# A change to a kernel

A Trainium2 kernel in Tile. Each change is traced through the code before it is run; then its result is given, and at the end why.

## The inputs

From the reference program:

~~~python
D_MODEL = 1024
BATCH = 1
SEQ = 2048
DEPTH = 2
GRID_W = 64
CTX_LEN = 256
D_MIX = D_MODEL
W_F = D_MIX // 4
W_ATT = D_MIX // 4
W_CONV = D_MIX // 4
W_POOL = D_MIX // 4
HEAD_DIM = 64
N_HEADS = W_ATT // HEAD_DIM
N_KV_HEADS = N_HEADS // 2
GQA = N_HEADS // N_KV_HEADS
KV_DIM = N_KV_HEADS * HEAD_DIM
ATT_SCALE = HEAD_DIM ** -0.5
ROPE_FREQS = HEAD_DIM // 4
ROPE_THETA = 10000.0
Q_BLOCK = 128
F_HEADS = 4
F_DIM = W_F // F_HEADS
CONV_W = 3
POOL_WINDOWS = (2, 4, 8, 16)
POOL_DIM = W_POOL // len(POOL_WINDOWS)
EPS = 1e-6
SPLIT_WIDTHS = (W_ATT, KV_DIM, KV_DIM, W_ATT, W_F, W_F, W_CONV, W_CONV, W_CONV, W_CONV, W_POOL, W_POOL)
D_IN = sum(SPLIT_WIDTHS)
kernel_name = "hymba_style_parallel_hybrid_dit"
_drawn_inputs = setup_inputs
def setup_inputs(seed: int = 0) -> dict:
    key = jax.random.key(seed)
    ks = jax.random.split(key, 20)
    f32 = jnp.float32
    nrm = lambda k, shape: jax.random.normal(k, shape, f32)
    return {
        "x": nrm(ks[0], (BATCH, SEQ, D_MODEL)),
        "c": nrm(ks[1], (BATCH, D_MODEL)),
        "ctx": nrm(ks[2], (BATCH, CTX_LEN, D_MODEL)),
        "c_ctx": nrm(ks[3], (D_MODEL,)),
        "w_mod": nrm(ks[4], (DEPTH, D_MODEL, 3 * D_MODEL)) * (0.5 * D_MODEL ** -0.5),
        "b_mod": nrm(ks[5], (DEPTH, 3 * D_MODEL)) * 0.02,
        "norm_g": 1.0 + 0.05 * nrm(ks[6], (DEPTH, D_MODEL)),
        "w_in": nrm(ks[7], (DEPTH, D_MODEL, D_IN)) * D_MODEL ** -0.5,
        "q_gain": 1.0 + 0.05 * nrm(ks[8], (DEPTH, HEAD_DIM)),
        "k_gain": 1.0 + 0.05 * nrm(ks[9], (DEPTH, HEAD_DIM)),
        "w_fourier": nrm(ks[10], (DEPTH, W_F, W_F)) * W_F ** -0.5,
        "conv_w": nrm(ks[11], (DEPTH, CONV_W, W_CONV)) * CONV_W ** -0.5,
        "conv_b": nrm(ks[12], (DEPTH, W_CONV)) * 0.02,
        "pool_w": nrm(ks[13], (DEPTH, len(POOL_WINDOWS), POOL_DIM, POOL_DIM)) * POOL_DIM ** -0.5,
        "pool_scale": 1.0 + 0.1 * nrm(ks[14], (DEPTH, W_POOL)),
        "w_out": nrm(ks[15], (DEPTH, D_MIX, D_MODEL)) * D_MIX ** -0.5,
    }
def setup_inputs(seed=0):
    import zlib
    import numpy as np
    out = dict(_drawn_inputs(seed))
    spreads = {}
    factors = {'ctx': 8.0,
     'c_ctx': 8.0,
     'b_mod': 2.788,
     'q_gain': 8.0,
     'k_gain': 8.0,
     'conv_b': 8.0,
     'pool_scale': 4.677}
    for name, (base, spread) in spreads.items():
        noise = np.random.default_rng([zlib.crc32(name.encode()), seed]).standard_normal(out[name].shape)
        drawn = base * np.exp(spread * noise) if base else spread * noise
        out[name] = __import__('jax').numpy.asarray(drawn.astype(out[name].dtype))
    for name, factor in factors.items():
        out[name] = (out[name] * factor).astype(out[name].dtype)
    return out
~~~

## The kernel

This version passes the check below. Parts that the changes do not touch are left out, as marked.

~~~python
import math
from contextlib import ExitStack
import numpy as np
import concourse.bass as bass
import concourse.tile as tile
from concourse import bass_isa, mybir
from concourse._compat import with_exitstack
F32 = mybir.dt.float32
F32R = mybir.dt.float32r
F16 = mybir.dt.float16
BF16 = mybir.dt.bfloat16
ACTF = mybir.ActivationFunctionType
# ... lines 13 to 17 left out
D = 1024
KC = 8
NCTX = 256
SEQ = 2048
G = NCTX + SEQ
EPS = 1e-6
BLK = [(0, 256)] + [(256 + 512 * i, 512) for i in range(4)]
Q0, K0, V0, ZA, UF, ZF, BC, CC, HC, ZC, UP, ZP = 0, 2, 3, 4, 6, 8, 10, 12, 14, 16, 18, 20
MO_F, MO_C, MO_P, MO_A = 0, 2, 4, 6
Z_F, Z_A, Z_C, Z_P = 0, 2, 4, 6
MIX_ROWS = [0, 1, 4, 5, 6, 7, 2, 3]
R_C, R_L, L_ROWS = 0, 16, 42
R_G, R_BM, R_CW, R_CB, R_PS = 0, 8, 32, 38, 40
# ... lines 31 to 34 left out
TINY = 1e-30
SMALL = 1e-17
@with_exitstack
def hybrid_kernel(ctx: ExitStack, tc: tile.TileContext, T, out):
    nc = tc.nc
    PE, ACT, DVE, POOL, SP = nc.tensor, nc.scalar, nc.vector, nc.gpsimd, nc.sync
# ... lines 41 to 45 left out
    wsp_p = pool("wsp", 6)
    mod_p = pool("mod", 2)
    sm = pool("sm", 3)
# ... lines 49 to 56 left out
    st_bank, mx_bank, pv_bank, fl_bank = (ring(t) for t in ("st", "mx", "pv", "fl"))
    tok_bank, aux_bank, gate_bank = ring("st", "pv"), ring("mx", "fl"), ring("st", "fl")
    def big(shape, dt, name):
        return slot.tile(shape, dt, tag="s", name=name)
    def wst(shape, dt, name):
        return wst_p.tile(shape, dt, tag="wst", name=name)
    mixd = tc.dram_tile([8, 128, G], F32, name="mixd")
    zd = tc.dram_tile([8, 128, G], F32, name="zd")
    qd = tc.dram_tile([18, 128, 4, 192], F16, name="qd")
    kd = tc.dram_tile([18, 128, 256], F16, name="kd")
    vd = tc.dram_tile([18, 128, 128], F32, name="vd")
    ud = tc.dram_tile([2, 18, 128, 128], F32, name="ud")
    xd = tc.dram_tile([G, D], F32, name="xd")
    id32 = const.tile([128, 128], F32, name="id32")
    SP.dma_start(out=id32, in_=T["k_id"])
    nvec = R_L + DEPTH * L_ROWS
    vrow = big([nvec, 128], F32, "vrow")
    SP.dma_start(out=vrow, in_=T["vecs"])
    id16 = const.tile([128, 128], F16, name="id16")
    DVE.tensor_copy(out=id16, in_=id32)
# ... lines 77 to 84 left out
    PE.transpose(out=pst[:, 0:nvec], in_=vrow, identity=id32[0:nvec, 0:nvec])
    DVE.tensor_copy(out=vec, in_=pst[:, 0:nvec])
# ... lines 87 to 89 left out
    ACT.copy(out=sc[:, :, 0:2], in_=sc32)
    DVE.tensor_tensor(out=sc[:, :, 2:4], in0=sc32, in1=sc[:, :, 0:2].bitcast(F32), op=ALU.subtract)
    gain = const.tile([128, DEPTH, 4, 64], F32, name="gain")
    edge = const.tile([128, 2, 16], F32, name="edge")
    invw = const.tile([128, 2], F32, name="invw")
    cd = const.tile([128, 2, 128], F32, name="cd")
    def col(L, r, n=1):
        o = R_L + L * L_ROWS + r
        return vec[:, o:o + n]
    def absmax(src, name="am"):
        mx = sm.tile([128, 1], F32, tag="mx", name="mx")
        DVE.tensor_reduce(out=mx, in_=src, axis=AX.X, op=ALU.max, apply_absolute_value=True)
        am = sm.tile([128, 1], F32, tag="am", name=name)
        POOL.partition_all_reduce(am, mx, 128, RED.absmax)
        return am
    def root(sumsq):
        q = sm.tile([128, 1], F32, tag="am", name="q")
        POOL.partition_all_reduce(q, sumsq, 128, RED.max)
# ... lines 108 to 115 stand in the diff
        return s, inv
    def split_scaled(src, s, hi, lo):
        ACT.activation(out=hi, in_=src, func=ACTF.Copy, scale=s)
        DVE.scalar_tensor_tensor(out=lo, in0=src, scalar=s, in1=hi, op0=ALU.mult, op1=ALU.subtract)
    modT = {}
    def modulate(L, c, bank, tp, wide=256):
        if L not in modT:
            modT[L] = mod_p.tile([128, 24, 2], F32, tag="modT", name="modT")
        o = bank()
        late = []
        def product(k, f, hi, lo):
            a = slice(f, f + wide)
            PE.matmul(out=o[0:4, a], lhsT=sc[:, k, :], rhs=hi, start=(k == 0 and f == 0), stop=False, skip_group_check=True)
            PE.matmul(out=o[0:2, a], lhsT=sc[:, k, 0:2], rhs=lo, start=False, stop=(k == KC - 1), skip_group_check=True)
        for i in range(KC // 2):
            w = (big if wide == 512 else wst)([128, 2, 512], F32, "wm")
            SP.dma_start(out=w, in_=T["w_mod"][L, c, i].rearrange("p (k f) -> p k f", k=2))
            for j in range(2):
                k = 2 * i + j
                for f in range(0, 512, wide):
                    a = slice(f, f + wide)
                    hi = tp.tile([128, wide], F32R, tag="hi", name="wmh")
                    ACT.copy(out=hi, in_=w[:, j, a])
                    lo = tp.tile([128, wide], F32R, tag="lo", name="wml")
                    DVE.tensor_tensor(out=lo, in0=w[:, j, a], in1=hi.bitcast(F32), op=ALU.subtract)
                    if late:
                        product(*late.pop())
# ... lines 143 to 149 stand in the diff
            PE.transpose(out=pt[:, j, :], in_=row[:, j * 128:(j + 1) * 128], identity=id32[0:4, 0:4])
        m = modT[L][:, 4 * c:4 * c + 4, :]
        DVE.tensor_tensor(out=m, in0=pt[:, :, 0:2], in1=col(L, R_BM + 4 * c, 4).unsqueeze(2).to_broadcast([128, 4, 2]), op=ALU.add)
        DVE.tensor_tensor(out=m, in0=pt[:, :, 2:4], in1=m, op=ALU.add)
    aff = {}
    def affine(L):
        m = modT[L]
        ab = mod_p.tile([128, 2, KC, 2], F32, tag="ab", name="ab")
        t = sm.tile([128, KC, 2], F32, tag="abt", name="abt")
        DVE.scalar_tensor_tensor(out=ab[:, 0], in0=m[:, 8:16, :], scalar=1.0,
                                 in1=col(L, R_G, 8).unsqueeze(2).to_broadcast([128, KC, 2]), op0=ALU.add, op1=ALU.mult)
        u = sm.tile([128, KC, 2], F32, tag="abu", name="abu")
        DVE.scalar_tensor_tensor(out=t, in0=ab[:, 0], scalar=-1.0, in1=ab[:, 0], op0=ALU.mult, op1=ALU.max)
        DVE.scalar_tensor_tensor(out=u, in0=m[:, 0:8, :], scalar=-1.0, in1=m[:, 0:8, :], op0=ALU.mult, op1=ALU.max)
        DVE.scalar_tensor_tensor(out=t, in0=t, scalar=32.0, in1=u, op0=ALU.mult, op1=ALU.add)
        am = absmax(t.rearrange("p k s -> p (k s)"))
        inv = mod_p.tile([128, 1], F32, tag="invh", name="invh")
        DVE.tensor_scalar(out=inv, in0=am, scalar1=TINY, scalar2=2.0 ** -14, op0=ALU.max, op1=ALU.mult)
        s = sm.tile([128, 1], F32, tag="sh", name="sh")
        DVE.reciprocal(s, inv)
        DVE.tensor_scalar(out=ab[:, 0], in0=ab[:, 0], scalar1=s, scalar2=None, op0=ALU.mult)
        DVE.tensor_scalar(out=ab[:, 1], in0=m[:, 0:8, :], scalar1=s, scalar2=None, op0=ALU.mult)
        aff[L] = (ab, inv)
    hT = {}
    def alloc_h(b):
        n = BLK[b][1]
        per = 2048 // n
        hT[b] = [[big([128, per, n], F16, f"h{b}{part}{i}") for i in range(KC // per)] for part in range(2)]
    def h_ap(b, part, k, t0, n, nk=1):
        per = 2048 // BLK[b][1]
        t = hT[b][part][k // per]
        return t[:, k % per, t0:t0 + n] if nk == 1 else t[:, k % per:k % per + nk, t0:t0 + n]
    def rms_scale(ss, n, count, tag):
        ms = sm.tile([128, 8], F32, tag=tag, name=tag)[:, 0:n]
# ... lines 184 to 221 stand in the diff
        ps = bank()[:, 0:n]
        for k in range(KC):
            for i, (wp, hp) in enumerate(PASSES):
                PE.matmul(out=ps, lhsT=w[:, wp, k, :], rhs=h_ap(b, hp, k, 0, n),
                          start=(k == 0 and i == 0), stop=(k == KC - 1 and i == 2))
            if k % 2:
                yield n
        return ps
    def tok_major(w, b):
        nt = BLK[b][1] // 128
        ps = tok_bank()[:, 0:nt * 128].rearrange("p (t f) -> p t f", f=128)
        for t in range(nt):
            for k in range(KC):
                for i, (wp, hp) in enumerate(PASSES):
                    PE.matmul(out=ps[:, t, :], lhsT=h_ap(b, hp, k, t * 128, 128), rhs=w[:, wp, k, :],
                              start=(k == 0 and i == 0), stop=(k == KC - 1 and i == 2))
        return ps
    stat = {}
    def track(L, o, spare):
        c = stat[L][1]
        ACT.activation(out=spare, in_=o, func=ACTF.Square, accum_out=stat[L][0][:, c:c + 1])
# ... lines 243 to 249 stand in the diff
        POOL.memset(zms, 0.0)
        vms = mod_p.tile([128, 8], F32, tag="vms", name="vms")
        POOL.memset(vms, 0.0)
        stat[L] = [mxs, 0, zms, 0, vms]
        def buf(name):
            return tp.tile([128, 512], F32, tag="s", name=name)
        def fourier_in(j, w, b):
            g0, n = BLK[b]
            ps = tok_major(w[0], b)
            u = buf("u")[:, 0:n].rearrange("p (t f) -> p t f", f=128)
            ACT.activation(out=u, in_=ps, func=ACTF.Copy, scale=w[1])
            SP.dma_start(out=ud[j, g0 // 128:(g0 + n) // 128].rearrange("t p f -> p t f"), in_=u)
        def values(w, b):
            g0, n = BLK[b]
            ps = tok_major(w[0], b)
# ... lines 265 to 271 stand in the diff
        DVE.tensor_scalar(out=gi, in0=gm, scalar1=TINY, scalar2=8.0 / 2.0 ** 14, op0=ALU.max, op1=ALU.mult)
        gs = sm.tile([128, 1], F32, tag="gs", name="gs")
        DVE.reciprocal(gs, gi)
        gk = sm.tile([128, 1], F32, tag="gk", name="gk")
        DVE.tensor_scalar(out=gk, in0=gm, scalar1=TINY, scalar2=LOGIT / 2.0 ** 14, op0=ALU.max, op1=ALU.mult)
        gq = tp.tile([128, 4, 64], F32, tag="gq", name="gq")
        DVE.tensor_scalar(out=gq[:, 0:2], in0=gain[:, L, 0:2], scalar1=gs, scalar2=None, op0=ALU.mult)
        DVE.tensor_scalar(out=gq[:, 2:4], in0=gain[:, L, 2:4], scalar1=gk, scalar2=None, op0=ALU.mult)
        def rope_table(b, key):
            i = 2 if key else 0
            if b == 0:
                return gq[:, i].unsqueeze(1).to_broadcast([128, 2, 64]), None
            tb = tp.tile([128, 2, 4, 64], F32, tag="rope", name="rope")
            t0 = (BLK[b][0] - NCTX) // 128
            SP.dma_start(out=tb, in_=T["k_rope"][:, :, t0:t0 + 4, :])
            for a in range(2):
                POOL.tensor_tensor(out=tb[:, a], in0=tb[:, a], in1=gq[:, i + a].unsqueeze(1).to_broadcast([128, 4, 64]), op=ALU.mult)
            return tb[:, 0], tb[:, 1]
        def heads(g, w, b, table):
            g0, n = BLK[b]
            nt = n // 128
            ps = tok_major(w[0], b)
            p4 = ps.rearrange("p t (h f) -> p t h f", h=2)
            sq = buf("sq")[:, 0:n]
            ACT.activation(out=sq.rearrange("p (t f) -> p t f", f=128), in_=ps, func=ACTF.Square, scale=w[1])
            ss = sm.tile([128, 8], F32, tag="ssq", name="ssq")[:, 0:2 * nt]
            DVE.tensor_reduce(out=ss, in_=sq.rearrange("p (a f) -> p a f", f=64), axis=AX.X, op=ALU.add)
            rs = rms_scale(ss, 2 * nt, 64, "rq")
            POOL.tensor_scalar(out=rs, in0=rs, scalar1=w[1], scalar2=1.0, op0=ALU.mult, op1=ALU.mult)
            q = buf("q")[:, 0:n]
            q4 = q.rearrange("p (t h f) -> p t h f", h=2, f=64)
            c, s = table
            DVE.tensor_tensor(out=q4, in0=p4, in1=c.unsqueeze(2).to_broadcast([128, nt, 2, 64]), op=ALU.mult)
            if s is not None:
                r = buf("r")[:, 0:n]
                r4 = r.rearrange("p (t h f) -> p t h f", h=2, f=64)
                for a in range(2):
                    DVE.tensor_tensor(out=r4[:, :, :, 32 * a:32 * a + 32], in0=p4[:, :, :, 32 - 32 * a:64 - 32 * a],
                                      in1=s[:, :, 32 * a:32 * a + 32].unsqueeze(2).to_broadcast([128, nt, 2, 32]), op=ALU.mult)
                POOL.tensor_tensor(out=q, in0=q, in1=r, op=ALU.add)
            q3 = q.rearrange("p (a f) -> p a f", f=64)
            DVE.tensor_tensor(out=q3, in0=q3, in1=rs.unsqueeze(2).to_broadcast([128, 2 * nt, 64]), op=ALU.mult)
            if g == K0:
                o = tp.tile([128, 4, 2, 2, 64], F16, tag="ko", name="ko")[:, 0:nt]
                oh = o[:, :, :, 0, :].rearrange("p t h f -> p (t h) f")
                ol = o[:, :, :, 1, :].rearrange("p t h f -> p (t h) f")
                ACT.copy(out=oh, in_=q3)
                POOL.tensor_tensor(out=ol, in0=q3, in1=oh, op=ALU.subtract)
                SP.dma_start(out=kd[g0 // 128:(g0 + n) // 128].rearrange("t p c -> p t c"),
                             in_=o.rearrange("p t h s f -> p t (h s f)"))
            else:
                o = tp.tile([128, 4, 2, 3, 64], F16, tag="qo", name="qo")[:, 0:nt]
                o3 = o.rearrange("p t h s f -> p (t h) s f")
                ACT.copy(out=o3[:, :, 0:2, :], in_=q3.unsqueeze(2).to_broadcast([128, 2 * nt, 2, 64]))
                POOL.tensor_tensor(out=o3[:, :, 2, :], in0=q3, in1=o3[:, :, 0, :], op=ALU.subtract)
# ... lines 327 to 350 stand in the diff
                z = tp.tile([128, 512], F32, tag="z", name="z")[:, 0:n]
                ACT.activation(out=z, in_=ps, func=ACTF.Silu, scale=iz)
                if row in (Z_A, Z_A + 1):
                    c = stat[L][3]
                    DVE.tensor_reduce(out=stat[L][2][:, c:c + 1], in_=z, axis=AX.X, op=ALU.max, apply_absolute_value=True)
                    stat[L][3] += 1
                SP.dma_start(out=zd[row, :, g0:g0 + n], in_=z)
    def local_groups(L, tp):
        blocks = layer_blocks(L)
        def ebuf(name):
            return tp.tile([128, 536], F32, tag="e", name=name)
# ... lines 362 to 373 left out
        for j in range(2):
# ... lines 375 to 377 left out
            tb = bb = None
            for b in blocks:
                g0, n = BLK[b]
                first, last = ends(b)
                pt, pb = tb, bb
                lo = 0 if first else -8
                hi = n if last else n - 8
# ... lines 385 to 387 left out
                ps = yield from feat_major(wc, b, fl_bank)
                c_sb = ebuf("c_sb")
                ACT.activation(out=c_sb[:, 0:n], in_=ps, func=ACTF.Copy, scale=ic)
                ps = yield from feat_major(wh, b, fl_bank)
                tb = ebuf("tb")
                DVE.scalar_tensor_tensor(out=tb[:, 16:16 + n], in0=ps, scalar=ih, in1=c_sb[:, 0:n], op0=ALU.mult, op1=ALU.mult)
                halo(tb, pt, b, 16)
                ps = yield from feat_major(wb, b, fl_bank)
                bb = ebuf("bb")
                ACT.activation(out=bb[:, 8:8 + n], in_=ps, func=ACTF.Copy, scale=ib)
# ... lines 398 to 411 stand in the diff
            POOL.memset(pw32, 0.0)
            for i in range(2):
                SP.dma_start(out=pw32[64 * i:64 * i + 64, 64 * i:64 * i + 64], in_=T["pool_w"][L, 2 * j + i])
            pw = tp.tile([128, 2, 128], F32R, tag="pw", name="pw")
            ACT.copy(out=pw[:, 0], in_=pw32)
            DVE.tensor_tensor(out=pw[:, 1], in0=pw32, in1=pw[:, 0].bitcast(F32), op=ALU.subtract)
            ub = None
            for b in blocks:
                g0, n = BLK[b]
                first, last = ends(b)
# ... lines 422 to 431 stand in the diff
                c0, c1 = 16 + lo, 16 + hi
                W = ebuf("W")
                def add(o, src, d, a, e, p0=0, p1=128):
                    POOL.tensor_tensor(out=o[p0:p1, a:e], in0=src[p0:p1, a - d[0]:e - d[0]], in1=src[p0:p1, a + d[1]:e + d[1]], op=ALU.add)
                A = ebuf("A")
                if j == 0:
                    add(W, ub, (1, 0), c0, c1, 0, 64)
                    add(A, ub, (1, 0), c0 - 1, c1 + 1, 64, 128)
                    add(W, A, (1, 1), c0, c1, 64, 128)
                else:
                    add(A, ub, (1, 0), c0 - 7, c1 + 7)
                    B = ebuf("B")
                    add(B, A, (1, 1), c0 - 6, c1 + 6)
                    add(W, B, (2, 2), c0, c1, 0, 64)
                    add(A, B, (2, 2), c0 - 4, c1 + 4, 64, 128)
                    add(W, A, (4, 4), c0, c1, 64, 128)
                if first:
# ... lines 449 to 470 stand in the diff
    def fourier(L, tp):
        def ub(shape, dt, name):
            return tp.tile(shape, dt, tag="u", name=name)
        wf = ub([128, 2, 256], F32, "wf")
        SP.dma_start(out=wf, in_=T["w_fourier"][L].rearrange("(j p) f -> p j f", p=128))
        wms = [tp.tile([128, 2, 2, 256], F32R, tag="wm", name=f"wm{i}") for i in range(2)]
        wm = lambda hl, cs, j, f: wms[hl][:, cs, j, 128 * f:128 * f + 128]
        for cs in range(2):
            for j in range(2):
                ps = mx_bank()[:, 0:256]
                PE.matmul(out=ps, lhsT=cd[:, cs, :], rhs=wf[:, j, :], start=True, stop=True)
                split_r((wms[0][:, cs, j, :], wms[1][:, cs, j, :]), ps)
        def dft(dst, terms, n):
            ps = mx_bank()[:, 0:256]
            k = 0
            for data, table in terms:
                for dp, tp_ in ((0, 0), (0, 1), (1, 0)):
                    PE.matmul(out=ps, lhsT=data[:, dp, :], rhs=table[:, tp_, :], start=(k == 0), stop=(k == 3 * len(terms) - 1))
                    k += 1
            split_r(dst, ps)
        c = math.cos(math.pi / 4)
        c1, c3 = math.cos(math.pi / 8), math.cos(3 * math.pi / 8)
        pq = {}
# ... lines 494 to 500 stand in the diff
            ee, ab_ = us
            def tt(o, a, b_, op, eng=DVE):
                eng.tensor_tensor(out=o, in0=a, in1=b_, op=op)
            def stt(o, a, s, b_, op1):
                DVE.scalar_tensor_tensor(out=o, in0=a, scalar=s, in1=b_, op0=ALU.mult, op1=op1)
            AD, SU = ALU.add, ALU.subtract
            tt(oo[:, 1:8], us[0][:, 1:8], us[1][:, 7:0:-1], SU)
            tt(ee[:, 1:8], us[0][:, 1:8], us[1][:, 7:0:-1], AD, POOL)
            tt(oo[:, 0], us[0][:, 0], us[1][:, 0], SU)
# ... lines 510 to 517 left out
            Dp = lambda i: cd_[:, 3 + i]
            b0, b1, e4, o4 = ee[:, 0], oo[:, 0], ee[:, 4], oo[:, 4]
            X = lambda i: tmp[:, i]
            tr, ti = {}, {}
            def piece(name):
# ... lines 523 to 529 stand in the diff
                split_r((trd[:, 0], trd[:, 1]), tr[k])
                terms = [(trd, tab[:, :, 128:384])]
                if k in ti:
                    tid = tp.tile([128, 2, 128], F32R, tag="td", name="tid")
                    split_r((tid[:, 0], tid[:, 1]), ti[k])
                    terms.append((tid, tab[:, :, 0:256]))
                if k % 4 == 0:
                    for hl in range(2):
                        pq[j, k // 4, hl] = big([128, 4, 256], F32R, "pq") if k < 8 else tp.tile([128, 1, 256], F32R, tag=f"pq8{j}{hl}", name="pq8")
# ... lines 539 to 592 left out
        if L == 0:
# ... lines 594 to 598 left out
            tab = ub([128, 2, 2, 256], F32R, "tabc")
            split_r((tab[:, 0], tab[:, 1]), tab32)
            pqs = [ub([128, 2, 2, 256], F32R, f"pqc{i}") for i in range(2)]
            for j in range(2):
                for k in range(2):
                    t32 = tp.tile([128, 128], F32, tag="t32", name="t32")
                    DVE.tensor_tensor(out=t32, in0=uc[:, j, 0, :], in1=uc[:, j, 1, :], op=ALU.subtract if k else ALU.add)
                    td = tp.tile([128, 2, 128], F32R, tag="td", name="td")
                    split_r((td[:, 0], td[:, 1]), t32)
                    dft((pqs[0][:, j, k, :], pqs[1][:, j, k, :]), [(td, tab[:, :, k, :])], 256)
            for f in range(2):
                e, osb = mix_channels(wm, f, lambda hl, j, s: pqs[hl][:, j, :, 128 * s:128 * s + 128], 2, tp)
# ... lines 611 to 648 left out
        osb = tp.tile([128, 4, 128], F32, tag="osb", name="osb")[:, 0:nk]
        ACT.copy(out=osb, in_=part(1))
# ... lines 651 to 656 left out
        DVE.tensor_copy(out=vinv, in_=vi)
        vmk = mod_p.tile([128, 1], F32, tag="vmk", name="vmk")
        DVE.tensor_copy(out=vmk, in_=vm)
# ... lines 660 to 692 left out
    class Head:
        def __init__(self, L, kvs, b, h, tp):
            self.L, self.kvs, self.b, self.h, self.tp = L, kvs, b, h, tp
        def front(self):
            b, h, tp, kvs = self.b, self.h, self.tp, self.kvs
            g0, n = BLK[b]
            nt = n // 128
# ... lines 700 to 702 left out
            pt = mx_bank(F16)
# ... lines 704 to 719 left out
            pt = mx_bank(F16)
# ... lines 721 to 730 left out
        def main(self):
            b, h, tp, V = self.b, self.h, self.tp, self.kvs["V"]
            n = BLK[b][1]
            nt = n // 128
# ... lines 735 to 768 left out
        def back(self, o32):
            L, b, h, tp, acc = self.L, self.b, self.h, self.tp, self.acc
            g0, n = BLK[b]
            nt = n // 128
            if h % 2 == 0:
                o32[0] = tp.tile([128, 4, 128], F32, tag="o32", name="o32")[:, 0:nt]
            o = o32[0]
            rc = sm.tile([128, 4], F32, tag="rc", name="rc")[:, 0:nt]
            DVE.reciprocal(rc, acc[:, :, 64])
# ... lines 778 to 783 stand in the diff
                SP.dma_start(out=zt, in_=zd[Z_A + j, :, g0:g0 + n])
                pt = mx_bank()
                for t in range(nt):
                    PE.transpose(out=pt[:, t * 128:(t + 1) * 128], in_=o[:, t, :], identity=id32)
                DVE.tensor_tensor(out=zt, in0=pt[:, 0:n], in1=zt, op=ALU.mult)
                SP.dma_start(out=mixd[MO_A + j, :, g0:g0 + n], in_=zt)
    def attention(heads):
        o32 = [None]
        for _ in heads[0].front():
            pass
        for i, hd in enumerate(heads):
            ahead = heads[i + 1].front() if i + 1 < len(heads) else iter(())
# ... lines 796 to 807 stand in the diff
        zm = absmax(zms)
        q = sm.tile([128, 1], F32, tag="mx", name="q")
        DVE.tensor_reduce(out=q, in_=mxs, axis=AX.X, op=ALU.max)
        mm = root(q)
        m = sm.tile([128, 1], F32, tag="mm", name="mm")
        DVE.tensor_tensor(out=m, in0=zm, in1=kvs["vm"], op=ALU.mult)
        DVE.tensor_tensor(out=m, in0=m, in1=mm, op=ALU.max)
        fs, fi = scales(m, 2.0 ** 14, "f", SMALL)
        f = mod_p.tile([128, 1], F32, tag="f", name="f")
        DVE.tensor_copy(out=f, in_=fs)
        fm["f"] = f
        s, wi = fm["wo"]
        for k in MIX_ROWS:
            st = wst([128, 1024], F32, "wst")
# ... lines 822 to 825 left out
        fm["inv"] = mod_p.tile([128, 1], F32, tag="oinvk", name="oinvk")
        DVE.tensor_tensor(out=fm["inv"], in0=fi, in1=wi, op=ALU.mult)
    def out_scale(L):
        del wo[:]
        wmx = sm.tile([128, 8], F32, tag="wmx", name="wmx")
        for k in range(KC):
            st = wst([128, 1024], F32, "wst")
# ... lines 833 to 835 left out
        DVE.tensor_reduce(out=q, in_=wmx, axis=AX.X, op=ALU.max)
        m = root(q)
        wi = mod_p.tile([128, 1], F32, tag="woi", name="woi")
        DVE.tensor_scalar(out=wi, in0=m, scalar1=SMALL, scalar2=2.0 ** -14, op0=ALU.max, op1=ALU.mult)
# ... lines 840 to 844 left out
        DVE.tensor_tensor(out=dg, in0=id32.unsqueeze(1).to_broadcast([128, 8, 128]),
                          in1=modT[L][:, 16:24, s_].unsqueeze(2).to_broadcast([128, 8, 128]), op=ALU.mult)
        g = tp.tile([128, 1024], F32, tag="gate", name="gate")
        for half in range(2):
# ... lines 849 to 852 left out
    def source(L, tok):
        if L > 0:
            return xd[tok:tok + 128]
        return T["ctx"][tok:tok + 128] if tok < NCTX else T["x"][tok - NCTX:tok - NCTX + 128]
    def project(L, blocks, tp):
        f = fm["f"]
        toks = [BLK[b][0] + t * 128 for b in blocks for t in range(BLK[b][1] // 128)]
        def load(tok):
            mx = tp.tile([128, 8, 128], F32, tag="mix", name="mix")
            SP.dma_start(out=mx, in_=mixd[:, :, tok:tok + 128].rearrange("c p t -> p c t"))
            xt = tp.tile([128, D], F32, tag="x", name="xt")
            SP.dma_start(out=xt, in_=source(L, tok))
            ml = tp.tile([128, 2, 8, 128], F16, tag="ml", name="ml")
            split_scaled(mx, f, ml[:, 0], ml[:, 1])
            return xt, ml
        for i, tok in enumerate(toks):
# ... lines 869 to 872 left out
            if i == 0:
                ahead = load(tok)
            xt, ml = ahead
            if i + 1 < len(toks):
                ahead = load(toks[i + 1])
# ... lines 878 to 890 left out
    def steps(gen, n):
        for _ in range(n):
            if next(gen, 0) == 0:
                return
    def chain(*gens):
        for g in gens:
            yield from g
    SP.dma_start(out=gain, in_=T["gains"].partition_broadcast(128))
    SP.dma_start(out=edge, in_=T["k_edge"])
# ... lines 900 to 923 stand in the diff
            steps(gen, 1)
            for j, (g, n) in enumerate(others):
                k = n * (i + 1) // total
                steps(g, k - done[j])
                done[j] = k
        for g, _ in others:
            steps(g, 1 << 30)
    for L in range(DEPTH):
# ... lines 932 to 948 stand in the diff
            out_scale(L)
            att = attention([Head(L, kvs, b, h, ap) for b in blocks for h in range(4)])
            early = blocks[:-2]
            n = sum(4 * (2 if b == 0 else 18) for b in early)
            spread(att, [(fill, 8 * 4 * nb - 8)], n)
        with ExitStack() as st:
            tp = TagPool(st, tc, f"p{L}", {"mix": 1, "ml": 2, "ot": 1, "gate": 1, "x": 2})
            project_setup(L, kvs)
            steps(att, 12)
            spread(att, [(project(L, early, tp), sum(BLK[b][1] // 16 for b in early))], 2 * 72 - 12)
            steps(att, 1)
            right.close()
# ... lines 961 to 976 stand in the diff
        self.p = {k: st.enter_context(tc.tile_pool(name=f"{name}_{k}", bufs=n, side=side, reuse_waits="tile")) for k, n in bufs.items()}
    def tile(self, shape, dt, tag, name):
        return self.p[tag].tile(shape, dt, tag=tag, name=name)
def _constants():
# ... lines 981 to 983 left out
    inv = (f4(10000.0) ** (-np.arange(16, dtype=f4) / f4(16))).astype(f4)
    pos = np.arange(SEQ)
    row = ((pos // 64).astype(f4)[:, None] * inv).astype(f8)
# ... lines 987 to 1012 left out
    invw = np.zeros((128, 2))
    for i, w in enumerate((2, 4, 8, 16)):
        j, r = i // 2, slice(64 * (i % 2), 64 * (i % 2) + 64)
        left, right = w // 2, w - 1 - w // 2
        invw[r, j] = 1.0 / w
# ... lines 1018 to 1023 left out
def kernel(**inputs):
# ... lines 1025 to 1035 left out
    for L in range(DEPTH):
# ... lines 1037 to 1051 left out
    arrays, T = {}, {}
    for name, v in ins.items():
        v = np.ascontiguousarray(v)
        arrays[f"in_{name}_dram"] = v
        T[name] = nc.dram_tensor(f"in_{name}_dram", v.shape, mybir.dt.from_np(v.dtype), kind="ExternalInput").ap()
# ... lines 1057 to 1061 left out
~~~

## The check

Each version is built for the chip and then run in the instruction-level simulator with its race detector on. The run must end, and the outputs must be finite and agree with the reference within bounds. A version can fail by a data race, a semaphore race, a deadlock, NaN or inf, wrong values, a read of memory that it has not written, or a refusal by the build. The simulator fills memory that was never written with NaN and refuses most reads of bytes that still belong to an earlier tile. Tile gives a tile its slot at its first write; tiles of one tag take their slots in the order in which the code first writes them, while other ready work may be reordered; a deadlock over slots is found when the kernel is built.

## Change 1, to the kernel above

~~~diff
--- before.py
+++ after.py
@@ -108,8 +108,9 @@
         r = sm.tile([128, 1], F32, tag="root", name="root")
         POOL.tensor_tensor(out=r, in0=q, in1=ph_, op=ALU.pow)
         return r
-    def scales(am, top, tag, floor=TINY):
-        inv = sm.tile([128, 1], F32, tag=tag + "i", name=tag + "i")
+    def scales(am, top, tag, floor=TINY, inv=None):
+        if inv is None:
+            inv = sm.tile([128, 1], F32, tag=tag + "i", name=tag + "i")
         DVE.tensor_scalar(out=inv, in0=am, scalar1=floor, scalar2=1.0 / top, op0=ALU.max, op1=ALU.mult)
         s = sm.tile([128, 1], F32, tag=tag + "s", name=tag + "s")
         DVE.reciprocal(s, inv)
@@ -143,7 +144,7 @@
                     late.append((k, f, hi, lo))
             yield
         product(*late.pop())
-        row = big([4, 512], F32, "row") if wide == 512 else tp.tile([4, 512], F32, tag="row", name="row")
+        row = tp.tile([4, 512], F32, tag="row", name="row")
         DVE.tensor_copy(out=row, in_=o[0:4])
         pt = bank()[:, 0:16].rearrange("p (g r) -> p g r", r=4)
         for j in range(4):
@@ -184,38 +185,54 @@
         POOL.tensor_scalar(out=ms, in0=ss, scalar1=1.0 / count, scalar2=EPS, op0=ALU.mult, op1=ALU.add)
         POOL.tensor_tensor(out=ms, in0=ms, in1=nh[:, 0:n], op=ALU.pow)
         return ms
-    def prep_tile(L, b, t, xt, tmp, psum):
-        ab, _ = aff[L]
+    def prep(L, b, tp, psum):
         s = 1 if b == 0 else 0
-        xn = tmp.tile([128, D], F32, tag="xn", name="xn")
-        ss = sm.tile([128, 1], F32, tag="ss", name="ss")
-        ACT.activation(out=xn, in_=xt, func=ACTF.Square, accum_out=ss)
-        rstd = rms_scale(ss, 1, D, "rx")
-        ACT.activation(out=xn, in_=xt, func=ACTF.Copy, scale=rstd)
-        for half in range(2):
-            pt = psum()
-            for j in range(4):
-                k = 4 * half + j
-                PE.transpose(out=pt[:, j * 128:(j + 1) * 128], in_=xn[:, k * 128:(k + 1) * 128], identity=id32)
-            h32 = tmp.tile([128, 4, 128], F32, tag="h32", name="h32")
-            for j in range(4):
-                k = 4 * half + j
-                DVE.tensor_scalar(out=h32[:, j, :], in0=pt[:, j * 128:(j + 1) * 128], scalar1=ab[:, 0, k, s:s + 1],
-                                  scalar2=ab[:, 1, k, s:s + 1], op0=ALU.mult, op1=ALU.add)
-            hi = h_ap(b, 0, 4 * half, t * 128, 128, 4)
-            ACT.copy(out=hi, in_=h32)
-            POOL.tensor_tensor(out=h_ap(b, 1, 4 * half, t * 128, 128, 4), in0=h32, in1=hi, op=ALU.subtract)
-    def load_w(L, g):
+        g0, n = BLK[b]
+        def load(t):
+            xt = tp.tile([128, D], F32, tag="x", name="xt")
+            ACT.dma_start(out=xt, in_=source(L, g0 + t * 128))
+            return xt
+        ahead = load(0)
+        for t in range(n // 128):
+            xt = ahead
+            if (t + 1) * 128 < n:
+                ahead = load(t + 1)
+            xn = tp.tile([128, D], F32, tag="xn", name="xn")
+            ss = sm.tile([128, 1], F32, tag="ss", name="ss")
+            ACT.activation(out=xn, in_=xt, func=ACTF.Square, accum_out=ss)
+            rstd = rms_scale(ss, 1, D, "rx")
+            ACT.activation(out=xn, in_=xt, func=ACTF.Copy, scale=rstd)
+            yield
+            if t == 0:
+                alloc_h(b)
+            for half in range(2):
+                pt = psum()
+                for j in range(4):
+                    k = 4 * half + j
+                    PE.transpose(out=pt[:, j * 128:(j + 1) * 128], in_=xn[:, k * 128:(k + 1) * 128], identity=id32)
+                h32 = tp.tile([128, 4, 128], F32, tag="h32", name="h32")
+                for j in range(4):
+                    k = 4 * half + j
+                    DVE.tensor_scalar(out=h32[:, j, :], in0=pt[:, j * 128:(j + 1) * 128], scalar1=aff[L][0][:, 0, k, s:s + 1],
+                                      scalar2=aff[L][0][:, 1, k, s:s + 1], op0=ALU.mult, op1=ALU.add)
+                hi = h_ap(b, 0, 4 * half, t * 128, 128, 4)
+                ACT.copy(out=hi, in_=h32)
+                POOL.tensor_tensor(out=h_ap(b, 1, 4 * half, t * 128, 128, 4), in0=h32, in1=hi, op=ALU.subtract)
+    def load_w(L, g, spare=False):
         st = wst([128, 1024], F32, "wst")
         SP.dma_start(out=st, in_=T["w_in"][L, g])
-        w = wsp_p.tile([128, 2, KC, 128], F16, tag="w", name="w")
+        w = big([128, 2, KC, 128], F16, "w") if spare else wsp_p.tile([128, 2, KC, 128], F16, tag="w", name="w")
         sq = sm.tile([128, 1], F32, tag="mx", name="sq")
         ACT.activation(out=w[:, 0].rearrange("p k f -> p (k f)").bitcast(BF16), in_=st, func=ACTF.Square, accum_out=sq)
-        s, m = scales(root(sq), 2.0 ** 14, "w", SMALL)
+        inv = (mod_p if spare else wsp_p).tile([128, 1], F32, tag="winv", name="winv")
+        s, _ = scales(root(sq), 2.0 ** 14, "w", SMALL, inv)
         split_scaled(st, s, w[:, 0].rearrange("p k f -> p (k f)"), w[:, 1].rearrange("p k f -> p (k f)"))
-        inv = wsp_p.tile([128, 1], F32, tag="winv", name="winv")
-        DVE.tensor_tensor(out=inv, in0=m, in1=aff[L][1], op=ALU.mult)
+        if L in aff:
+            unscale(L, inv)
         return w, inv
+    def unscale(L, inv):
+        DVE.tensor_tensor(out=inv, in0=inv, in1=aff[L][1], op=ALU.mult)
+    TOKEN_W = (UF, UF + 1, K0, V0, Q0, Q0 + 1)
     PASSES = ((0, 0), (1, 0), (0, 1))
     def feat_major(w, b, bank):
         n = BLK[b][1]
@@ -243,7 +260,7 @@
         stat[L][1] += 1
     def layer_blocks(L):
         return list(range(5)) if L == 0 else list(range(1, 5))
-    def token_groups(L, tp):
+    def token_groups(L, tp, ws):
         mxs = mod_p.tile([128, 80], F32, tag="mxs", name="mxs")
         POOL.memset(mxs, 0.0)
         zms = mod_p.tile([128, 16], F32, tag="zms", name="zms")
@@ -265,7 +282,7 @@
             v = buf("vr")[:, 0:n]
             ACT.activation(out=v.rearrange("p (t f) -> p t f", f=128), in_=ps, func=ACTF.Copy, scale=w[1])
             DVE.tensor_reduce(out=vms[:, b:b + 1], in_=v, axis=AX.X, op=ALU.max, apply_absolute_value=True)
-            SP.dma_start(out=vd[g0 // 128:(g0 + n) // 128].rearrange("t p f -> p t f"), in_=v.rearrange("p (t f) -> p t f", f=128))
+            ACT.dma_start(out=vd[g0 // 128:(g0 + n) // 128].rearrange("t p f -> p t f"), in_=v.rearrange("p (t f) -> p t f", f=128))
         gm = sm.tile([128, 1], F32, tag="gm", name="gm")
         DVE.tensor_reduce(out=gm, in_=gain[:, L, 0, :], axis=AX.X, op=ALU.max, apply_absolute_value=True)
         gi = sm.tile([128, 1], F32, tag="gi", name="gi")
@@ -327,24 +344,31 @@
                 h0 = 2 * (g - Q0)
                 SP.dma_start(out=qd[g0 // 128:(g0 + n) // 128, :, h0:h0 + 2, :].rearrange("t p h c -> p t (h c)"),
                              in_=o.rearrange("p t h s f -> p t (h s f)"))
-        wu = [load_w(L, UF), load_w(L, UF + 1)]
-        wv, wk = load_w(L, V0), load_w(L, K0)
-        wq = [load_w(L, Q0), load_w(L, Q0 + 1)]
+        ws = ws + [load_w(L, g) for g in TOKEN_W[len(ws):]]
+        wu, (wk, wv), wq = ws[0:2], ws[2:4], ws[4:6]
         def block(b):
             on = b in layer_blocks(L)
             if on:
                 for j in range(2):
+                    yield
                     fourier_in(j, wu[j], b)
-            heads(K0, wk, b, rope_table(b, True))
+            table = rope_table(b, True)
+            yield
+            heads(K0, wk, b, table)
+            yield
             values(wv, b)
             if on:
                 table = rope_table(b, False)
                 for j in range(2):
+                    yield
                     heads(Q0 + j, wq[j], b, table)
         return block
     def gate_groups(L, tp):
-        for row, g in enumerate((ZF, ZF + 1, ZA, ZA + 1, ZC, ZC + 1, ZP, ZP + 1)):
-            wz, iz = load_w(L, g)
+        groups = (ZF, ZF + 1, ZA, ZA + 1, ZC, ZC + 1, ZP, ZP + 1)
+        ws = [load_w(L, g, i < 2) for i, g in enumerate(groups[0:2])]
+        for row, g in enumerate(groups):
+            ws += [load_w(L, g) for g in groups[row + 2:row + 3]]
+            wz, iz = ws[row]
             for b in layer_blocks(L):
                 g0, n = BLK[b]
                 ps = yield from feat_major(wz, b, gate_bank)
@@ -398,14 +422,48 @@
                 halo(bb, pb, b, 8)
                 y = ebuf("y")[:, 0:w]
                 c0 = 16 + lo
-                POOL.tensor_scalar(out=y, in0=tb[:, c0:c0 + w], scalar1=col(L, R_CW + 2 + j), scalar2=col(L, R_CB + j),
-                                   op0=ALU.mult, op1=ALU.add)
+                ACT.activation(out=y, in_=tb[:, c0:c0 + w], func=ACTF.Identity, scale=col(L, R_CW + 2 + j), bias=col(L, R_CB + j))
                 DVE.scalar_tensor_tensor(out=y, in0=tb[:, c0 - 1:c0 - 1 + w], scalar=col(L, R_CW + j), in1=y, op0=ALU.mult, op1=ALU.add)
                 DVE.scalar_tensor_tensor(out=y, in0=tb[:, c0 + 1:c0 + 1 + w], scalar=col(L, R_CW + 4 + j), in1=y, op0=ALU.mult, op1=ALU.add)
                 POOL.tensor_tensor(out=y, in0=y, in1=bb[:, 8 + lo:8 + hi], op=ALU.mult)
                 POOL.tensor_tensor(out=y, in0=y, in1=z, op=ALU.mult)
                 track(L, y, z)
                 SP.dma_start(out=mixd[MO_C + j, :, g0 + lo:g0 + hi], in_=y)
+        late = []
+        def differences(j, W, ub, z, w, c0):
+            DVE.scalar_tensor_tensor(out=W[:, c0:c0 + w], in0=W[:, c0:c0 + w], scalar=invw[:, j:j + 1], in1=ub[:, c0:c0 + w],
+                                     op0=ALU.mult, op1=ALU.subtract)
+            dh = tp.tile([128, 520], F32R, tag="dh", name="dh")
+            dl = tp.tile([128, 520], F32R, tag="dl", name="dl")
+            ACT.copy(out=dh[:, 0:w], in_=W[:, c0:c0 + w])
+            DVE.tensor_tensor(out=dl[:, 0:w], in0=W[:, c0:c0 + w], in1=dh[:, 0:w].bitcast(F32), op=ALU.subtract)
+            return dh, dl
+        def mixed(j, pw, d, z, w, g):
+            dh, dl = d
+            o = ebuf("o")[:, 0:w]
+            for a, e in ((0, min(w, 512)), (512, w)):
+                if e <= a:
+                    continue
+                ps = fl_bank()[:, 0:e - a]
+                PE.matmul(out=ps, lhsT=pw[:, 0], rhs=dh[:, a:e], start=True, stop=False)
+                PE.matmul(out=ps, lhsT=pw[:, 1], rhs=dh[:, a:e], start=False, stop=False)
+                PE.matmul(out=ps, lhsT=pw[:, 0], rhs=dl[:, a:e], start=False, stop=True)
+                DVE.scalar_tensor_tensor(out=o[:, a:e], in0=ps, scalar=col(L, R_PS + j), in1=z[:, a:e], op0=ALU.mult, op1=ALU.mult)
+            track(L, o, z)
+            SP.dma_start(out=mixd[MO_P + j, :, g:g + w], in_=o)
+        def finish(p, stage):
+            if stage == 0:
+                z = ebuf("zp")[:, 0:p["w"]]
+                SP.dma_start(out=z, in_=zd[Z_P + p["j"], :, p["g"]:p["g"] + p["w"]])
+                p["z"] = z
+                p["d"] = differences(p["j"], p["W"], p["ub"], z, p["w"], p["c0"])
+            else:
+                mixed(p["j"], p["pw"], p["d"], p["z"], p["w"], p["g"])
+        def due(step):
+            while late and late[0][0] <= step:
+                _, p, stage = late.pop(0)
+                finish(p, stage)
+        step = 0
         for j in range(2):
             wu, iu = load_w(L, UP + j)
             pw32 = tp.tile([128, 128], F32, tag="pw32", name="pw32")
@@ -422,10 +480,15 @@
                 pu = ub
                 lo = 0 if first else -8
                 hi = n if last else n - 8
-                w = hi - lo
-                z = ebuf("zp")[:, 0:w]
-                SP.dma_start(out=z, in_=zd[Z_P + j, :, g0 + lo:g0 + hi])
-                ps = yield from feat_major(wu, b, fl_bank)
+                gen = feat_major(wu, b, fl_bank)
+                for _ in range(KC // 2):
+                    yield next(gen)
+                    step += 1
+                    due(step)
+                try:
+                    next(gen)
+                except StopIteration as e:
+                    ps = e.value
                 ub = ebuf("ub")
                 ACT.activation(out=ub[:, 16:16 + n], in_=ps, func=ACTF.Copy, scale=iu)
                 halo(ub, pu, b, 16)
@@ -449,22 +512,14 @@
                     POOL.tensor_tensor(out=W[:, c0:c0 + 8], in0=W[:, c0:c0 + 8], in1=edge[:, j, 0:8], op=ALU.mult)
                 if last:
                     POOL.tensor_tensor(out=W[:, c1 - 8:c1], in0=W[:, c1 - 8:c1], in1=edge[:, j, 8:16], op=ALU.mult)
-                DVE.scalar_tensor_tensor(out=W[:, c0:c1], in0=W[:, c0:c1], scalar=invw[:, j:j + 1], in1=ub[:, c0:c1], op0=ALU.mult, op1=ALU.subtract)
-                dh = tp.tile([128, 520], F32R, tag="dh", name="dh")
-                dl = tp.tile([128, 520], F32R, tag="dl", name="dl")
-                ACT.copy(out=dh[:, 0:w], in_=W[:, c0:c1])
-                DVE.tensor_tensor(out=dl[:, 0:w], in0=W[:, c0:c1], in1=dh[:, 0:w].bitcast(F32), op=ALU.subtract)
-                o = ebuf("o")[:, 0:w]
-                for a, e in ((0, min(w, 512)), (512, w)):
-                    if e <= a:
-                        continue
-                    ps = fl_bank()[:, 0:e - a]
-                    PE.matmul(out=ps, lhsT=pw[:, 0], rhs=dh[:, a:e], start=True, stop=False)
-                    PE.matmul(out=ps, lhsT=pw[:, 1], rhs=dh[:, a:e], start=False, stop=False)
-                    PE.matmul(out=ps, lhsT=pw[:, 0], rhs=dl[:, a:e], start=False, stop=True)
-                    DVE.scalar_tensor_tensor(out=o[:, a:e], in0=ps, scalar=col(L, R_PS + j), in1=z[:, a:e], op0=ALU.mult, op1=ALU.mult)
-                track(L, o, z)
-                SP.dma_start(out=mixd[MO_P + j, :, g0 + lo:g0 + hi], in_=o)
+                p = {"j": j, "pw": pw, "W": W, "ub": ub, "g": g0 + lo, "w": hi - lo, "c0": c0}
+                late.append((step + 5, p, 0))
+                late.append((step + 7, p, 1))
+                late.sort(key=lambda e: e[0])
+        while late:
+            yield 0
+            step += 1
+            due(step)
     def split_r(dst, src, act_in=None):
         ACT.copy(out=dst[0], in_=src)
         DVE.tensor_tensor(out=dst[1], in0=src, in1=dst[0].bitcast(F32), op=ALU.subtract)
@@ -494,7 +549,7 @@
         for j in range(2):
             us = [ub([128, 8, 128], F32, f"u{j}{i}") for i in range(2)]
             for i in range(2):
-                SP.dma_start(out=us[i], in_=ud[j, 2 + 8 * i:10 + 8 * i].rearrange("t p f -> p t f"))
+                ACT.dma_start(out=us[i], in_=ud[j, 2 + 8 * i:10 + 8 * i].rearrange("t p f -> p t f"))
             oo = ub([128, 8, 128], F32, "oo")
             cd_ = ub([128, 8, 128], F32, "cd_")
             tmp = ub([128, 8, 128], F32, "ftmp")
@@ -523,7 +578,7 @@
                 return tp.tile([128, 128], F32, tag="t32", name=name)
             def emit(k):
                 dtab = tp.tile([128, 384], F32, tag="dtab", name="dtab")
-                SP.dma_start(out=dtab, in_=T["k_dft"][k])
+                ACT.dma_start(out=dtab, in_=T["k_dft"][k])
                 tab = tp.tile([128, 2, 384], F32R, tag="tab", name="tab")
                 split_r((tab[:, 0], tab[:, 1]), dtab)
                 trd = tp.tile([128, 2, 128], F32R, tag="td", name="trd")
@@ -778,6 +833,11 @@
             DVE.tensor_scalar(out=rc, in0=rc, scalar1=self.kvs["vinv"], scalar2=None, op0=ALU.mult)
             POOL.tensor_tensor(out=acc[:, :, 0:64], in0=acc[:, :, 0:64], in1=acc[:, :, 66:130], op=ALU.add)
             DVE.tensor_tensor(out=o[:, :, h % 2 * 64:h % 2 * 64 + 64], in0=acc[:, :, 0:64], in1=rc.unsqueeze(2).to_broadcast([128, nt, 64]), op=ALU.mult)
+        def close(self, o32):
+            b, h, tp = self.b, self.h, self.tp
+            g0, n = BLK[b]
+            nt = n // 128
+            o = o32[0]
             if h % 2:
                 j = h // 2
                 zt = tp.tile([128, 512], F32, tag="zt", name="zt")[:, 0:n]
@@ -796,12 +856,15 @@
             for j, _ in enumerate(hd.main()):
                 if j == 1 and i:
                     heads[i - 1].back(o32)
+                if j == (1 if heads[i].b == 0 else 3) and i:
+                    heads[i - 1].close(o32)
                 if j % 3 == 0:
                     next(ahead, 0)
                 yield
             for _ in ahead:
                 pass
         heads[-1].back(o32)
+        heads[-1].close(o32)
     wo, gate, fm = [], {}, {}
     def project_setup(L, kvs):
         mxs, _, zms, _, _ = stat[L]
@@ -900,24 +963,26 @@
     SP.dma_start(out=invw, in_=T["k_invw"])
     SP.dma_start(out=cd, in_=T["k_cd"])
     TOKEN = {"s": 4, "ko": 1, "qo": 1, "rope": 1, "gq": 1}
-    def prep(L, b, tp, psum):
-        alloc_h(b)
-        g0, n = BLK[b]
-        for t in range(n // 128):
-            xt = tp.tile([128, D], F32, tag="x", name="xt")
-            SP.dma_start(out=xt, in_=source(L, g0 + t * 128))
-            prep_tile(L, b, t, xt, tp, psum)
     with ExitStack() as st:
-        tp = TagPool(st, tc, "s0", {**TOKEN, "x": 4, "xn": 2, "h32": 2, "hi": 2, "lo": 2})
-        for _ in chain(*(modulate(0, c, aux_bank, tp, 512) for c in range(4))):
-            pass
+        tp = TagPool(st, tc, "s0", {**TOKEN, "x": 4, "xn": 2, "h32": 2, "hi": 2, "lo": 2, "row": 1})
+        ws = []
+        ahead = prep(0, 0, tp, aux_bank)
+        for c in range(4):
+            for _ in modulate(0, c, aux_bank, tp, 512):
+                pass
+            ws += [load_w(0, g) for g in TOKEN_W[c:c + 1]]
+            if c == 1:
+                steps(ahead, 1)
         affine(0)
-        prep(0, 0, tp, aux_bank)
-        block = token_groups(0, tp)
+        for w in ws:
+            unscale(0, w[1])
+        steps(ahead, 9)
+        block = token_groups(0, tp, ws)
         for b in range(5):
-            if b + 1 < 5:
-                prep(0, b + 1, tp, aux_bank)
-            block(b)
+            ahead = prep(0, b + 1, tp, aux_bank) if b + 1 < 5 else iter(())
+            for _ in block(b):
+                steps(ahead, 1)
+            steps(ahead, 9)
     def spread(gen, others, total):
         done = [0] * len(others)
         for i in range(total):
@@ -932,17 +997,21 @@
         blocks = layer_blocks(L)
         nb = len(blocks)
         with ExitStack() as st:
-            tags = {"u": 5, "wm": 2, "t32": 3, "td": 3, "osb": 1, "dtab": 1, "tab": 1, "pq800": 1, "pq801": 1, "pq810": 1, "pq811": 1, "z": 2}
-            tags.update({"row": 1, "hi": 2, "lo": 2} if L == 0 else {"dtab": 2, "tab": 2, "td": 4})
+            tags = {"row": 1, "hi": 2, "lo": 2} if L == 0 else {}
+            tags.update({"u": 5, "wm": 2, "t32": 3, "td": 3, "osb": 1, "dtab": 1, "tab": 1, "pq800": 1, "pq801": 1, "pq810": 1, "pq811": 1, "z": 2})
+            if L:
+                tags.update({"dtab": 2, "tab": 2, "td": 4})
             fp = TagPool(st, tc, f"f{L}", tags)
             mods = chain(*(modulate(i, c, pv_bank, fp) for i, c in ([(0, 4), (0, 5)] + [(1, c) for c in range(6)] if L == 0 else [])))
-            spread(gate_groups(L, fp), [(fourier(L, fp), 30), (mods, 40)], 8 * 4 * nb + 1)
+            gates = gate_groups(L, fp)
+            steps(gates, 1)
+            spread(gates, [(fourier(L, fp), 30), (mods, 40)], 8 * 4 * nb + 1 - 1)
             if L == 0:
                 affine(1)
         right = ExitStack()
         ap = TagPool(right, tc, f"a{L}", {"qb": 2, "o32": 1, "qhh": 2, "qlm": 2, "p32": 2, "ph": 3, "pl": 3, "acc": 1, "zt": 2}, "right")
         with ExitStack() as st:
-            lp = TagPool(st, tc, f"l{L}", {"e": 9, "pw32": 1, "pw": 1, "dh": 1, "dl": 1})
+            lp = TagPool(st, tc, f"l{L}", {"e": 10, "pw32": 1, "pw": 2, "dh": 1, "dl": 1})
             fill = local_groups(L, lp)
             steps(fill, 2 * 4)
             kvs = keys_values(L, ap)
@@ -961,16 +1030,19 @@
             late = project(L, blocks[-2:], tp)
             if L + 1 < DEPTH:
                 with ExitStack() as st2:
-                    sp = TagPool(st2, tc, f"s{L + 1}", {**TOKEN, "s": 3, "x": 2, "xn": 1, "h32": 1}, "right")
-                    block = token_groups(L + 1, sp)
+                    sp = TagPool(st2, tc, f"s{L + 1}", {**TOKEN, "s": 2, "x": 2, "xn": 1, "h32": 2}, "right")
+                    block = token_groups(L + 1, sp, [])
+                    for b in range(2):
+                        for _ in prep(L + 1, b, sp, mx_bank):
+                            steps(late, 4)
                     for b in range(5):
-                        prep(L + 1, b, sp, mx_bank)
-                        if b == 2:
+                        ahead = prep(L + 1, b + 2, sp, mx_bank) if b + 2 < 5 else iter(())
+                        for _ in block(b):
+                            steps(ahead, 1)
+                            steps(late, 8)
+                        steps(ahead, 9)
+                        if b == 0:
                             steps(late, 1 << 30)
-                        steps(late, 16)
-                        if b:
-                            block(b - 1)
-                    block(4)
             steps(late, 1 << 30)
 class TagPool:
     def __init__(self, st, tc, name, bufs, side=None):
~~~

### Trace

1. The hunks in order.
 - `scales`: optional `inv`.
 - `modulate`: `row` always from `tp`.
 - `prep`: becomes a generator; `x` loaded one tile ahead on ACT's queue.
 - `load_w`: `spare` puts `w` in `big` and `winv` in `mod_p`; `unscale` split off.
 - `token_groups`: takes `ws`; `block` yields.
 - `values`, `ud`-into-`us` and `k_dft` transfers move to ACT's queue.
 - `gate_groups`: weights loaded two ahead.
 - Convolution: middle tap by ACT Identity.
 - Pooling: tail deferred through `late`, using tags `e`, `dh`, `dl`, `pw`, the `fl` banks, and `mixd` rows 6 and 7 less MO_P's offset (MO_P = 4, so rows 4 and 5).
 - Attention: `close` split from `back`.
 - Driver: start-up, gate stepping, `e` 10, `pw` 2, right-side `s` 2 and `h32` 2, prep two blocks ahead.

2. `scales` with `inv` given writes that tile by `tensor_scalar`, then `reciprocal` reads it. `load_w` computes `inv`, and `if L in aff: unscale(L, inv)` multiplies it once. In start-up, c = 0..3 load TOKEN_W[0..3] with `aff` empty. `affine(0)` follows, then `unscale(0, w[1])` over those four. `token_groups` loads the last two with `aff` present. Each of the six gets one multiplication, before its first use as a scale. Order UF, UF+1, K0, V0, Q0, Q0+1 matches `wu, (wk, wv), wq`. Tag `row` exists in `s0` and in `f0`.

3. Does `prep` read what nobody has written? In start-up `steps(ahead, 1)` at c = 1 stops before `alloc_h`, so `aff[L]` is first touched after `affine(0)`. For four tiles it yields four times, so `steps(ahead, 9)` exhausts it. At the layer change, `late` covers blocks 3 and 4. `prep(L+1, 3, ...)` is made in iteration b = 1, after `if b == 0: steps(late, 1 << 30)` has issued the `xd` writes. Blocks 0 to 2 belong to `early`. The reads therefore come after the writes in code order, and Tile adds the waits.

4. Can right-side `s` = 2 lock? `heads` writes `sq`, `q`, `r` in turn. `sq` is finished after the reduction into `ss`, which needs neither `q` nor `r`. `r` takes its slot while `q` holds the other. There is no cycle.

5. The gate weights: rows 0 and 1 come from `big` with `winv` in `mod_p`; row r + 2 is loaded when row r begins. `ws[row]` exists for rows 0 to 7. The Identity ACTIVATE computes `scale * in + bias`, as the Trainium skill's "ScalarE: Activation LUTs" states, so the removed POOL product and sum are replaced by the same formula with [128, 1] operands.

6. `close` at j = 1 for block 0 runs after `back` in the same trip; for others at j = 3. `back` of the following head resets `o32[0]` one head later, and the last head closes at the end. `zt` keeps its DMA, product and store in order.

7. Slot order in the deferred pooling, j = 1: per block `ub, A, B, W`, with `zp` and `o` of the previous block between. Suppose `zp_i` has to reuse `ub_i`'s slot. The last reader of `ub_i` is the `scalar_tensor_tensor` in `differences`. Its parameter `z` is unused there, so it does not wait for `zp_i`. It can run first and free the slot. `pw` = 2 covers j = 0's tail running under j = 1's weights. No lock follows from the printed lines.

8. When do the deferred stages run? Pool blocks take four yields each. `step` counts across both j. At L = 0, nb = 5, so the body of pool block m (m = 0..9) runs at step 4m + 4 and appends stage 0 at 4m + 9 and stage 1 at 4m + 11. First trip: m = 0, step 4, stages at 9 and 11, both inside block m = 2. Middle: m = 4, step 20, stages at 25 and 27, inside m = 6. Last two: m = 8, body at 36, stages at 41 and 43; m = 9, body at 40, stages at 45 and 47. Steps 41 to 47 exist only in `while late: yield 0`.

9. Is that last loop driven to its end? `steps` reads `if next(gen, 0) == 0: return`, so a yielded 0 looks like an exhausted generator. The earlier yields of `feat_major` are `yield n`, 256 or 512, and continue. Normal yields of `fill`: convolution 3 × 4 × 5 × 2 = 120, pooling 4 × 5 × 2 = 40, total 160.

10. The driver takes 8 by `steps(fill, 2 * 4)`. `spread(att, [(fill, 8 * 4 * nb - 8)], n)` has 152 for `fill`, and n = 4 × (2 + 18 + 18) = 152, so one step per trip. That consumes exactly 160 yields. Then `for g, _ in others: steps(g, 1 << 30)` makes one `next`: step becomes 40, `due(40)` finds nothing, block m = 9's body is issued, its two entries are appended, and `yield 0` is reached. `steps` returns at once. The code after `spread` calls `steps` on `att` and `late` (the `project` generator), never on `fill`. The tails of m = 8 and m = 9 are never issued.

11. What goes missing? m = 8 and 9 are j = 1, b = 3 and 4. Their `mixed` calls hold the only stores of `mixd[MO_P + 1, ...]`, row 5, for `g0 + lo` onward. For b = 3, g0 = 1280 and lo = -8, so columns 1272 to 2303 of row 5 are unwritten at L = 0. No earlier layer exists to have filled them.

12. Who reads them? `project(L, early, tp)` covers blocks 0 to 2, tokens to 1279. Its last tile, tok = 1152, loads `mixd[:, :, 1152:1280]` with columns 1272 to 1279 of row 5 never written. `late`, over blocks 3 and 4, reads the remainder. These bytes are in the source of the load into `mx`, which feeds `split_scaled` and the output matmuls. At L = 1, nb = 4, `fill` has 128 yields, 8 + 120 are consumed, and the same cut-off recurs.

13. Weighing: the lost tails follow from integer counts and `steps`' test, on every schedule, independently of slot sizes in left-out lines. Other places examined show no cycle or race. The forecast is a read of `mixd` bytes that nothing wrote, first in the projection of layer 0; NaN, the fill of such bytes, could be the form in which it is reported.

Verdict before the run: it reads memory that it has not written, or goes out of bounds (chance of passing: 4 in 100).

### Result

The version produced NaN or inf.

~~~text
NonfiniteError: mixd_87 has 1024 nan elements, 0.78125%
~~~

## Trying a fix

Steps 8 to 12 found this. `mixd_87` with 1024 nan elements at 0.78125% fits one [8, 128, 128] load, 131072 elements, holding 128 partitions times columns 1272 to 1279 of row 5: tile 1152. The drain loop's `yield 0` must stop meaning exhausted.

~~~diff
--- before.py
+++ after.py
@@ -518,5 +518,5 @@
                 late.sort(key=lambda e: e[0])
         while late:
-            yield 0
+            yield 1
             step += 1
             due(step)
~~~

With a nonzero yield, `steps(g, 1 << 30)` in `spread` runs the loop to step 47 at layer 0 and step 39 at layer 1, so every pooled store and `track` is issued before `project_setup`. The tails add `zp` and `o` tiles of tag `e`, reusing slots whose readers do not wait for them. Everything after the first projection has not been seen running, so a second hidden fault remains possible but unlikely. Chance of passing: 87 in 100.

The patched version passed the check.

The run bears the cause out: with `yield 1`, `steps` drains `late` to its end, and build, race detector and values pass in the simulator (the patched version was not run on a chip). This cures the fault, since the missing stores are now issued. It gives up nothing of the change and adds no ordering. The printed driver shows no second place to mend. No hunk was tested alone.

## Why change 1 failed

The deciding rule comes from the code: to `steps`, through `if next(gen, 0) == 0: return`, a yielded 0 ends that call just as the end of the generator would, so what stands behind the 0 is issued only if the generator is driven again. Here the call that met the 0 was the last one on `fill`. Before the change `local_groups` yielded only the `yield n` of `feat_major`, and each pooling tail stood in its own block's body, so the last `next` issued it. A chip would be harmed too: the stores are absent from the program, so `project` would use whatever DRAM held (not run).

The trace in hindsight. The cause was reached. Steps 8 to 10 decided it: the stage arithmetic, the test in `steps`, and the count of consumed yields. Steps 11 and 12 then located the row and columns. The message names neither, but its element count fits them.

Step 1 has a slip: its "rows 6 and 7 less MO_P's offset" does not give rows 4 and 5, because 6 and 7 are the `zd` rows from Z_P; the `mixd` rows are MO_P + j, which are 4 and 5 as its bracket says. Step 13 named a read of unwritten bytes first and NaN as a possible form of report; the check reported NaN.

The patched version settles the slot doubts of steps 4 and 7 for the build and simulator only. Step 6 rested on the left-out body of `main`, step 7 on the left-out `halo`, and step 11's `lo = -8` on the left-out `ends`, which the message's count, equal to eight columns of one row, fits. No second fault showed.

To carry over. When a change defers stores to a generator's tail, check what each yielded value means to the driver that drains it, and count whether the driver's last call reaches the generator's end.
